# A change to a kernel

A Trainium2 kernel in Tile for eight cores. Each change is traced through the code before it is run; then its result is given, and at the end why.

## The inputs

From the reference program:

~~~python
D_MODEL = 1024
BATCH = 1
SEQ = 1024
DEPTH = 2
N_META = 16
N_MIXERS = 2
N_ATTN_LAYERS = (DEPTH + N_MIXERS - 1) // N_MIXERS
N_REC_LAYERS = DEPTH // N_MIXERS
HEAD_DIM = 128
N_Q_HEADS = D_MODEL // HEAD_DIM
N_KV_HEADS = 2
GROUP = N_Q_HEADS // N_KV_HEADS
ATTN_IN = (N_Q_HEADS + 2 * N_KV_HEADS) * HEAD_DIM
WINDOW = 128
ATTN_BLOCK = 128
ROPE_THETA = 10000.0
REC_HEAD_DIM = 128
N_REC_HEADS = D_MODEL // REC_HEAD_DIM
REC_IN = 5 * D_MODEL
REC_CHUNK = 64
D_FF = 4 * D_MODEL
EPS = 1e-6
kernel_name = "hybrid_swa_hgrn2_meta_encoder"
_drawn_inputs = setup_float32
def setup_float32(seed: int = 0) -> dict:
    key = jax.random.key(0)
    ks = jax.random.split(key, 16)
    nrm = lambda k, shape, scale: jax.random.normal(k, shape, jnp.float32) * scale
    return {
        "x": nrm(ks[0], (BATCH, SEQ, D_MODEL), 1.0),
        "meta_tokens": nrm(ks[1], (N_META, D_MODEL), 1.0),
        "mix_norm_w": 1.0 + nrm(ks[2], (DEPTH, D_MODEL), 0.02),
        "mlp_norm_w": 1.0 + nrm(ks[3], (DEPTH, D_MODEL), 0.02),
        "attn_w_in": nrm(ks[4], (N_ATTN_LAYERS, D_MODEL, ATTN_IN), D_MODEL ** -0.5),
        "attn_w_out": nrm(ks[5], (N_ATTN_LAYERS, N_Q_HEADS * HEAD_DIM, D_MODEL), (N_Q_HEADS * HEAD_DIM) ** -0.5),
        "attn_q_norm_w": 1.0 + nrm(ks[6], (N_ATTN_LAYERS, HEAD_DIM), 0.02),
        "attn_k_norm_w": 1.0 + nrm(ks[7], (N_ATTN_LAYERS, HEAD_DIM), 0.02),
        "attn_sink": nrm(ks[8], (N_ATTN_LAYERS, N_Q_HEADS), 0.5),
        "rec_w_in": nrm(ks[9], (N_REC_LAYERS, D_MODEL, REC_IN), D_MODEL ** -0.5),
        "rec_w_out": nrm(ks[10], (N_REC_LAYERS, D_MODEL, D_MODEL), D_MODEL ** -0.5),
        "rec_lb_fwd": nrm(ks[11], (DEPTH, D_MODEL), 0.5),
        "rec_lb_bwd": nrm(ks[12], (DEPTH, D_MODEL), 0.5),
        "rec_out_norm_w": 1.0 + nrm(ks[13], (N_REC_LAYERS, REC_HEAD_DIM), 0.02),
        "mlp_w_up": nrm(ks[14], (DEPTH, D_MODEL, D_FF), D_MODEL ** -0.5),
        "mlp_w_down": nrm(ks[15], (DEPTH, D_FF, D_MODEL), D_FF ** -0.5),
    }
def setup_float32(seed=0):
    import zlib
    import numpy as np
    out = dict(_drawn_inputs(seed))
    spreads = {}
    factors = {'mix_norm_w': 4.807,
     'attn_q_norm_w': 8.0,
     'attn_k_norm_w': 8.0,
     'attn_sink': 8.0,
     'rec_lb_fwd': 5.987,
     'rec_lb_bwd': 5.963,
     'rec_out_norm_w': 20.901,
     'mlp_norm_w': 7.107}
    for name, (base, spread) in spreads.items():
        noise = np.random.default_rng([zlib.crc32(name.encode()), seed]).standard_normal(out[name].shape)
        drawn = base * np.exp(spread * noise) if base else spread * noise
        out[name] = __import__('jax').numpy.asarray(drawn.astype(out[name].dtype))
    for name, factor in factors.items():
        out[name] = (out[name] * factor).astype(out[name].dtype)
    return out
def setup_inputs():
    return {k: jnp.asarray(v).astype(jnp.bfloat16) for k, v in setup_float32(0).items()}
~~~

## The kernel

This version passes the check below. Parts that the changes do not touch are left out, as marked.

~~~python
import ml_dtypes
import numpy as np
from concourse import bass, mybir
F32, BF, HF = mybir.dt.float32, mybir.dt.bfloat16, mybir.dt.float16
ACT, ALU = mybir.ActivationFunctionType, mybir.AluOpType
AX = mybir.AxisListType
EPS = 1e-6
NEG = -1e30
ALL = [list(range(8))]
def input_shard_spec():
    return {}
def _tables():
    bf = ml_dtypes.bfloat16
    inv = 10000.0 ** (-np.arange(0, 128, 2, dtype=np.float64) / 128)
    ang = np.arange(1040, dtype=np.float64)[:, None] * inv[None, :]
    cos = np.concatenate([np.cos(ang), np.cos(ang)], 1).T
    sin = np.concatenate([np.sin(ang), np.sin(ang)], 1).T
    cs = np.zeros((8, 2, 128, 400), np.float32)
    mask = np.full((8, 128, 400), NEG, np.float32)
    a = np.arange(128)
    for c in range(8):
        blocks = [(c - 1) % 8, (c + 1) % 8, c]
        pos = np.concatenate([16 + 128 * b + a for b in blocks] + [np.arange(16)])
        cs[c, 0], cs[c, 1] = cos[:, pos], sin[:, pos]
        if c > 0:
            mask[c, :, 0:128] = np.where(a[:, None] <= a[None, :], 0.0, NEG)
        if c < 7:
            mask[c, :, 128:256] = np.where(a[None, :] <= a[:, None], 0.0, NEG)
        mask[c, :, 256:400] = 0.0
    mm = np.zeros((64, 144), np.float32)
    m = np.arange(64) % 16
    mm[:, :128] = np.where(a[None, :] <= 112 + m[:, None], 0.0, NEG)
    sel = (np.arange(64)[:, None] // 16 == np.arange(4)[None, :]).astype(np.float32)
    rot = np.zeros((128, 128), np.float32)
    rot[np.arange(64) + 64, np.arange(64)] = -1.0
    rot[np.arange(64), np.arange(64) + 64] = 1.0
    ident = np.eye(128, dtype=np.float32)
    q64 = np.arange(64)
    same = a[:, None] // 32 == q64[None, :] // 16
    rec = np.zeros((8, 137), np.float32)
    for c in range(8):
        m = rec[c, :128].reshape(8, 8, 2)
        for j in range(8):
            for i in range(8):
                m[j, i, 0] = j < i < c
                m[j, i, 1] = c < i < j
        rec[c, 128 + c] = 0.0 if c == 0 else -30000.0
        rec[c, 136] = c == 0
    blk = (a[:, None] // 16) == (a[None, :] // 16)
    mf = (blk & (a[None, :] >= a[:, None])).astype(np.float32)
    mb = (blk & (a[None, :] <= a[:, None])).astype(np.float32)
    return dict(
        cs=cs, mask=mask.astype(bf), mm=mm.astype(bf), sel=sel,
        mats=np.stack([ident, rot, np.ones((128, 128)), mf, mb], 1).astype(bf),
        half=np.stack([ident, rot], 1).astype(np.float16),
        halves=np.concatenate([same & (a[:, None] % 32 < 16), same & (a[:, None] % 32 >= 16)], 1).astype(bf),
        scanm=np.tile(np.concatenate([np.arange(512) % 128 != 0, np.arange(64) % 16 != 0]).astype(np.float32), (128, 1)),
        rec=np.repeat(rec[:, None, :], 128, 1),
    )
def kernel(tc, ins, outs):
    nc = tc.nc
    V, S, G, T = nc.vector, nc.scalar, nc.gpsimd, nc.tensor
    dma = nc.sync.dma_start
    pid = nc.sync.partition_id()
    tabs = {k: nc.inline_tensor(v, name="tab_" + k) for k, v in _tables().items()}
    with (
        tc.tile_pool(name="const", bufs=1) as cp,
        tc.tile_pool(name="wring", bufs=8) as wp,
        tc.tile_pool(name="keep", bufs=1) as kp,
        tc.psum_pool(name="ps", bufs=8) as pp,
    ):
        def psum(shape, dt=F32):
            return pp.tile(shape, dt, tag="b", name="b")
        zeros = cp.tile([128, 512], BF, name="zeros")
        V.memset(zeros[:], 0.0)
        def psum_acc(shape):
            t = psum(shape)
            n = int(np.prod(shape[1:]))
            f = t[:] if len(shape) == 2 else t[:].rearrange("p a b -> p (a b)")
            T.matmul(f, zeros[:, 0:128], zeros[:, 0:n], start=True, stop=False, skip_group_check=True)
            return t
        def wtile(src):
            t = wp.tile([128, src.shape[1], src.shape[2]], BF, tag="w", name="w")
            dma(out=t[:], in_=src)
            return t
        S.preload_act_table_set("natural_log_exp_and_others")
        eps = cp.tile([128, 1], F32, name="eps")
        V.memset(eps[:], EPS)
        lnqs = cp.tile([128, 1], F32, name="lnqs")
        V.memset(lnqs[:], float(-0.5 * np.log(128.0)))
        def rstd_of(out, ss, n, bias=0.0):
            S.activation(out, ss, ACT.Ln, bias=eps[0 : out.shape[0], :], scale=1.0 / n)
            S.activation(out, out, ACT.Exp, scale=-0.5, bias=bias)
        hT = kp.tile([128, 8, 144], F32, name="hT")
        mats = cp.tile([128, 5, 128], BF, name="mats")
        ident, ones = mats[:, 0, :], mats[:, 2, :]
        mask_dir = [mats[:, 3, :], mats[:, 4, :]]
        half = cp.tile([128, 2, 128], HF, name="half")
        hident, rotm = half[:, 0, :], half[:, 1, :]
        vecs = cp.tile([128, 67], F32, name="vecs")
        W_MIX, W_MLP, W_QG, W_KG, W_LBF, W_LBB, W_ON = 0, 16, 32, 33, 34, 50, 66
        with tc.tile_pool(name="attn", bufs=1) as ap:
            x = ins["x"][0]
            xs = []
            for b, blk in enumerate([(pid + 7) % 8, (pid + 1) % 8, pid]):
                t = ap.tile([128, 1024], BF, name="x%d" % b)
                dma(out=t[:], in_=x[bass.ds(blk * 128, 128), :])
                xs.append(t)
            xm = ap.tile([16, 1024], BF, name="xm")
# ... lines 110 to 114 left out
            rows = ap.tile([67, 128], BF, name="rows")
# ... lines 116 to 126 left out
            cs = ap.tile([128, 2, 400], F32, name="cs")
            dma(out=cs[:], in_=tabs["cs"][bass.ds(pid, 1), :, :, :].rearrange("o t p n -> p (o t) n"))
            wq = [wtile(w_in[:, :, 0:512]), wtile(w_in[:, :, 512:1024])]
            mask = ap.tile([128, 400], BF, name="mask")
            dma(out=mask[:], in_=tabs["mask"][bass.ds(pid, 1), :, :].rearrange("o p n -> p (o n)"))
            mmask = ap.tile([64, 144], BF, name="mmask")
            dma(out=mmask[:], in_=tabs["mm"][:, :])
            sel = ap.tile([64, 4], F32, name="sel")
            dma(out=sel[:], in_=tabs["sel"][:, :])
            sinkb = ap.tile([128, 8], BF, name="sinkb")
            dma(out=sinkb[:], in_=ins["attn_sink"][0:1, :].partition_broadcast(128))
            ss = ap.tile([128, 4], F32, name="ss")
            V.memset(ss[:], 1.0)
            for b in (2, 3, 0, 1):
                n = xs[b].shape[0]
                junk = ap.tile([128, 1024], BF, tag="junk", name="junk", bufs=2)
# ... lines 143 to 148 left out
            rstd = ap.tile([128, 4], F32, name="rstd")
            rstd_of(rstd[:], ss[:], 1024)
            xh = []
            for b in range(4):
                n = xs[b].shape[0]
                t = ap.tile([n, 1024], HF, name="xh%d" % b)
# ... lines 155 to 159 left out
            hnT = ap.tile([128, 8, 400], HF, name="hnT")
# ... lines 161 to 170 left out
            kT = ap.tile([128, 2, 400], HF, name="kT")
            qT = ap.tile([128, 8, 144], HF, name="qT")
            def qk_sq(p, nh, n, bias):
                sq = ap.tile([128, 432], BF, tag="qksq", name="qksq", bufs=3)[:, 0 : nh * n]
                S.activation(sq, p, ACT.Square)
                return sq
            def qk_norm(p, sq, gain, nh, n, bias):
                pss = psum([128, nh * n])
                T.matmul(pss[:], ones, sq, start=True, stop=True)
                rs = ap.tile([128, 432], F32, tag="qkr", name="qkr", bufs=2)[:, 0 : nh * n]
                rstd_of(rs, pss[:], 128, bias)
                g = ap.tile([128, 432], HF, tag="qkg", name="qkg", bufs=3)[:, 0 : nh * n]
                V.scalar_tensor_tensor(out=g, in0=p, scalar=gain, in1=rs, op0=ALU.mult, op1=ALU.mult)
                return g
            def qk_rope(g, out, nh, n, ctab, stab):
                pr = psum([128, nh * n])
                T.matmul(pr[:], rotm, g, start=True, stop=True)
                t1 = ap.tile([128, 432], F32, tag="qk1", name="qk1", bufs=2)[:, 0 : nh * n]
                t2 = ap.tile([128, 432], F32, tag="qk2", name="qk2", bufs=2)[:, 0 : nh * n]
                sh = lambda v: v.rearrange("p (h n) -> p h n", h=nh)
                bc = lambda v: v.unsqueeze(1).broadcast_to([128, nh, n])
                G.tensor_tensor(sh(t1), sh(g), bc(ctab), ALU.mult)
                V.tensor_tensor(sh(t2), sh(pr[:]), bc(stab), ALU.mult)
                V.tensor_tensor(out, sh(t1), sh(t2), ALU.add)
            vb = ap.tile([128, 3, 256], BF, name="vb")
            vm = ap.tile([16, 256], BF, name="vm")
            GAIN_K, GAIN_Q = vecs[:, W_KG : W_KG + 1], vecs[:, W_QG : W_QG + 1]
            def k_mm(g):
                p = psum([128, 400])
                for ko in range(8):
                    T.matmul(p[:], wkv[:, ko, 128 * g : 128 * g + 128], hnT[:, ko, :], start=ko == 0, stop=ko == 7)
                return p[:], qk_sq(p[:], 1, 400, 0.0)
            def v_mm(b):
                n = xs[b].shape[0]
                p = psum([128, 256])
                for ko in range(8):
                    T.matmul(p[0:n, :], hnT[:, ko, 128 * b : 128 * b + n], wkv[:, ko, 256:512], start=ko == 0, stop=ko == 7)
                V.tensor_copy(vb[:, b, :] if b < 3 else vm[:], p[0:n, :])
            def q_mm(i):
                p = psum([128, 2, 144])
                for h in (2 * i, 2 * i + 1):
                    for ko in range(8):
                        T.matmul(p[:, h % 2, :], wq[h // 4][:, ko, 128 * (h % 4) : 128 * (h % 4) + 128],
                                 hnT[:, ko, 256:400], start=ko == 0, stop=ko == 7)
                f = p[:].rearrange("p h n -> p (h n)")
                return f, qk_sq(f, 2, 144, lnqs[:])
# ... lines 217 to 240 left out
            def residual(half):
                p = psum([128, 4, 144], BF)
                for i in range(4):
                    ko = 4 * half + i
                    T.transpose(p[:, i, 0:128], xs[2][:, 128 * ko : 128 * ko + 128], ident)
                    T.transpose(p[:, i, 128:144], xm[:, 128 * ko : 128 * ko + 128], ident[0:16, 0:16])
                V.tensor_copy(hT[:, 4 * half : 4 * half + 4, :], p[:])
# ... lines 248 to 250 left out
            qm = ap.tile([128, 8, 16], HF, name="qm")
# ... lines 252 to 254 left out
            sink = ap.tile([128, 8], F32, name="sink")
            nsink = ap.tile([128, 8], F32, name="nsink")
            V.tensor_copy(sink[:], sinkb[:])
            V.tensor_scalar(nsink[:], sinkb[:], -1.0, None, ALU.mult)
            oT = ap.tile([128, 8, 144], BF, name="oT")
            def softmax(p, n, cols, sk, nsk, nh, name):
                nm = ap.tile([128, 4], F32, tag="nm" + name, name="nm", bufs=2)[0:n, 0:nh]
                den = ap.tile([128, 4], F32, tag="den" + name, name="den", bufs=2)[0:n, 0:nh]
                es = ap.tile([128, 4], F32, tag="es" + name, name="es", bufs=2)[0:n, 0:nh]
                pr = ap.tile([128, nh, cols], BF, tag="pr" + name, name="pr", bufs=2)
# ... lines 265 to 275 left out
            def scores(g):
                ph = []
                for i in range(4):
                    p = psum([128, 400])
                    T.matmul(p[:], qT[:, 4 * g + i, 0:128], kT[:, g, :], start=True, stop=False)
                    T.matmul(p[:], ident, mask[:], start=False, stop=True)
                    ph.append(p[:])
                return softmax(ph, 128, 400, sink[:, 4 * g : 4 * g + 4], nsink[:, 4 * g : 4 * g + 4], 4, "r")
            def attend(g, pr):
                pt = ap.tile([128, 3, 4, 128], BF, tag="pt", name="pt", bufs=2)
                ptm = ap.tile([16, 4, 128], BF, tag="ptm", name="ptm", bufs=2)
# ... lines 287 to 300 left out
            msk = ap.tile([64, 2, 4], F32, name="msk")
            ms = ap.tile([64, 2, 2], F32, name="ms")
# ... lines 303 to 306 left out
            def meta_scores(g):
                p = psum([64, 144])
                T.matmul(p[:], qm[:, 4 * g : 4 * g + 4, :].rearrange("p h n -> p (h n)"), kT[:, g, 256:400], start=True, stop=False)
                T.matmul(p[:], ident[0:64, 0:64], mmask[:], start=False, stop=True)
                return softmax([p[:]], 64, 144, ms[:, g, 0:1], ms[:, g, 1:2], 1, "m")
            def meta_attend(g, pr):
                p = psum([128, 2, 64], BF)
                T.transpose(p[:, 0, :], pr[0:64, 0, 0:128], ident[0:64, 0:64])
                T.transpose(p[0:16, 1, :], pr[0:64, 0, 128:144], ident[0:64, 0:64])
                mt = ap.tile([128, 64], BF, tag="mt", name="mt", bufs=2)
                mt2 = ap.tile([16, 64], BF, tag="mt2", name="mt2", bufs=2)
                V.tensor_copy(mt[:], p[:, 0, :])
                V.tensor_copy(mt2[:], p[0:16, 1, :])
                po = psum([128, 4, 16])
                T.matmul(po[:], vb[:, 2, 128 * g : 128 * g + 128], mt[:], start=True, stop=False)
                T.matmul(po[:], vm[:, 128 * g : 128 * g + 128], mt2[:], start=False, stop=True)
                S.copy(oT[:, 4 * g : 4 * g + 4, 128:144], po[:])
# ... lines 324 to 338 left out
        def feature_norm(pool, wcol, n, out):
            sq = pool.tile([128, 8, n], BF, tag="nsq", name="nsq")
            p = psum([128, n])
            for q in range(4):
                S.activation(sq[:, 2 * q : 2 * q + 2, :], hT[:, 2 * q : 2 * q + 2, 0:n], ACT.Square)
                for ko in (2 * q, 2 * q + 1):
                    T.matmul(p[:], ones, sq[:, ko, :], start=ko == 0, stop=ko == 7)
            rs = pool.tile([128, n], F32, tag="nrs", name="nrs")
            rstd_of(rs[:], p[:], 1024)
            for ko in range(8):
                V.scalar_tensor_tensor(out=out[:, ko, :], in0=hT[:, ko, 0:n], scalar=vecs[:, wcol + ko : wcol + ko + 1],
                                       in1=rs[:], op0=ALU.mult, op1=ALU.mult)
        def mlp_up(pool, wu, hn, n, bufs=3):
            z = pool.tile([128, 4, n], BF, tag="z", name="z", bufs=bufs)
            for half in range(2):
                p = psum([128, 2, n])
                for i in range(2):
                    c = 128 * (2 * half + i)
                    for ko in range(8):
                        T.matmul(p[:, i, :], wu[:, ko, c : c + 128], hn[:, ko, :], start=ko == 0, stop=ko == 7)
                r = pool.tile([128, 2, n], BF, tag="r", name="r", bufs=3)
                S.activation(r[:], p[:], ACT.Relu)
                V.tensor_tensor(z[:, 2 * half : 2 * half + 2, :], r[:], r[:], ALU.mult)
            return z
        def mlp_src(layer):
            up = ins["mlp_w_up"][layer].rearrange("(ko p) n -> p ko n", p=128)
            dn = ins["mlp_w_down"][layer].rearrange("(c k p) n -> c p k n", p=128, k=4)
            return up, dn
        with tc.tile_pool(name="mlp0", bufs=1) as mp:
            hn = mp.tile([128, 8, 144], BF, name="hn")
# ... lines 369 to 371 left out
            def down(c, z):
                wd = wtile(dn[c])
                for f in range(8):
                    for kk in range(4):
                        T.matmul(acc[f // 3][:, f % 3, :], wd[:, kk, 128 * f : 128 * f + 128], z[:, kk, :],
                                 start=False, stop=c == 7 and kk == 3, skip_group_check=True)
# ... lines 378 to 386 left out
        om = kp.tile([128, 8, 128], BF, name="om")
        with tc.tile_pool(name="rec", bufs=1) as rp:
            w_rec = ins["rec_w_in"][0].rearrange("(ko p) n -> p ko n", p=128)
            rec_w = lambda t, hh: wtile(w_rec[:, :, 1024 * t + 512 * hh : 1024 * t + 512 * hh + 512])
            scanm = rp.tile([128, 576], F32, name="scanm")
            dma(out=scanm[:], in_=tabs["scanm"][:, :])
            halves = rp.tile([128, 128], BF, name="halves")
            dma(out=halves[:], in_=tabs["halves"][:, :])
            rtab = rp.tile([128, 137], F32, name="rtab")
            dma(out=rtab[:], in_=tabs["rec"][bass.ds(pid, 1), :, :].rearrange("o p n -> p (o n)"))
            lb = rp.tile([128, 2, 2, 8], F32, name="lb")
# ... lines 398 to 407 left out
            KA_SZ, KB_SZ = 5 * 512 + 64, 3 * 512 + 128
            KA = [rp.tile([128, KA_SZ], BF, name="KA%d" % d) for d in range(2)]
            KB = [rp.tile([128, KB_SZ], BF, name="KB%d" % d) for d in range(2)]
            for d in range(2):
                G.memset(KA[d][:], 0.0)
                G.memset(KB[d][:], 0.0)
            mine = rp.tile([128, 8, 144], BF, name="mine")
            feature_norm(rp, W_MIX + 8, 144, mine)
            send = rp.tile([128, 2080], BF, name="send")
            recv = rp.tile([128, 8, 2080], BF, name="recv")
            logs = rp.tile([128, 2, 8], F32, name="logs")
            flat = lambda v: v.rearrange("p h n -> p (h n)")
            r32 = lambda: rp.tile([128, 4, 128], F32, tag="r32", name="r32", bufs=4)
            r16 = lambda name, bufs: rp.tile([128, 4, 128], BF, tag=name, name=name, bufs=bufs)
            def proj_wide(t, hh, evac):
                w = rec_w(t, hh)
                for half in range(2):
                    p = psum([128, 2, 144])
                    for i in range(2):
                        c = 128 * (2 * half + i)
                        for ko in range(8):
                            T.matmul(p[:, i, :], w[:, ko, c : c + 128], mine[:, ko, :], start=ko == 0, stop=ko == 7)
                    evac(half, p)
            def proj(t, hh):
                w = rec_w(t, hh)
                p = psum([128, 4, 128])
                for i in range(4):
                    for ko in range(8):
                        T.matmul(p[:, i, :], w[:, ko, 128 * i : 128 * i + 128], mine[:, ko, 0:128], start=ko == 0, stop=ko == 7)
                return p
            S.preload_act_table_set("sigmoid_and_others")
            UNITS = ((0, 0), (1, 0), (0, 1), (1, 1))
            sig = {}
            sigm = rp.tile([128, 8, 16], F32, name="sigm")
            for d, hh in UNITS:
                s = rp.tile([128, 4, 128], F32, name="sig%d%d" % (d, hh))
                sig[d, hh] = s
                def gates(half, p):
                    S.activation(s[:, 2 * half : 2 * half + 2, :], p[:, :, 0:128], ACT.Sigmoid)
                    o = 4 * hh + 2 * half
                    S.activation(sigm[:, o : o + 2, :], p[:, :, 128:144], ACT.Sigmoid)
# ... lines 449 to 453 left out
            vtok = rp.tile([128, 8, 128], BF, name="vtok")
            vmt = rp.tile([16, 8, 128], BF, name="vmt")
            for hh in range(2):
                vT = rp.tile([128, 4, 144], BF, tag="vT", name="vT", bufs=1)
# ... lines 458 to 465 left out
            um = rp.tile([128, 8, 128], BF, name="um")
            g_, k_ = {}, {}
            qc = rp.tile([128, 2, 8, 128], BF, name="qc")
            last = lambda v: v[:, :, 127:128].broadcast_to([128, 4, 128])
            def totals(d, hh):
                hs = slice(4 * hh, 4 * hh + 4)
# ... lines 472 to 479 left out
                g = f
                S.activation(g[:], f[:], ACT.Ln)
                cum = r32()
                V.tensor_tensor_scan(flat(cum[:]), scanm[:, 0:512], flat(g[:]), 0.0, ALU.mult, ALU.add)
# ... lines 484 to 496 left out
                g_[d, hh], k_[d, hh] = g, k
# ... lines 498 to 505 left out
                out = send[:, 1024 * d + 512 * hh : 1024 * d + 512 * hh + 512].rearrange("p (h n) -> p h n", h=4)
                if d == 1:
                    S.copy(out, pu[:])
                    return
                m = rp.tile([128, 4, 4, 16], F32, tag="m", name="m", bufs=2)
                gm, cm, tm, km = (m[:, i] for i in range(4))
                S.activation(gm, sigm[:, hs, :], ACT.Ln)
                V.tensor_tensor_scan(flat(cm), scanm[:, 512:576], flat(gm), 0.0, ALU.mult, ALU.add)
                V.tensor_tensor(tm, cm[:, :, 15:16].broadcast_to([128, 4, 16]), cm, ALU.subtract)
                S.activation(tm, tm, ACT.Exp)
                V.tensor_scalar(km, sigm[:, hs, :], -1.0, 1.0, ALU.mult, ALU.add)
                kcm = rp.tile([128, 4, 16], BF, tag="kcm", name="kcm", bufs=2)
                V.tensor_tensor(kcm[:], km, tm, ALU.mult)
                p = psum([16, 4, 128], BF)
                for i in range(4):
                    T.transpose(p[:, i, :], kcm[:, i, :], ident)
                kmt = rp.tile([16, 4, 128], BF, tag="kmt", name="kmt", bufs=2)
                V.tensor_copy(kmt[:], p[:])
                p = psum([128, 4, 128])
                for i in range(4):
                    T.matmul(p[:, i, :], kmt[:, i, :], vmt[:, 4 * hh + i, :], start=True, stop=True)
                S.copy(um[:, hs, :], p[:])
                dm = rp.tile([128, 4], F32, tag="dm", name="dm", bufs=2)
                S.activation(dm[:], logs[:, 0, hs], ACT.Exp)
                V.tensor_scalar(dm[:], dm[:], rtab[:, 136:137], None, ALU.mult)
                for i in range(4):
                    V.scalar_tensor_tensor(out=out[:, i, :], in0=um[:, 4 * hh + i, :], scalar=dm[:, i : i + 1],
                                           in1=pu[:, i, :], op0=ALU.mult, op1=ALU.add)
            for d, hh in UNITS:
                totals(d, hh)
            logf = logs[:].rearrange("p d h -> p (d h)")
            V.tensor_copy(send[:, 2048:2064], logf)
            V.tensor_tensor(send[:, 2064:2080], logf, send[:, 2048:2064], ALU.subtract)
            with tc.collective(replica_groups=ALL, shared_outs=[recv[:]], sems=1) as cc:
                inc = cc.remote_dma_broadcast_einops(recv[:], send[:], remote_sem=cc.sems[0], repeat="R p f -> S p R f")
                cc.wait_inc(cc.sems[0], inc, acquire=[recv[:]])
            zq = [proj(0, hh) for hh in range(2)]
            zg = [proj(4, hh) for hh in range(2)]
            e4_, i4_, sm_, t32_ = {}, {}, {}, {}
            for d, hh in UNITS:
# ... lines 546 to 550 left out
                e4, i4 = r16("e4", 4), r16("i4", 4)
                S.activation(e4[:], g_[d, hh][:], ACT.Exp)
                S.activation(i4[:], g_[d, hh][:], ACT.Exp, scale=-1.0)
                sm = rp.tile([128, 288], F32, tag="sm", name="sm", bufs=4)
                T4, P4, T16 = sm[:, 0:128], sm[:, 128:256], sm[:, 256:288]
                V.tensor_copy(T4, g[:, :, 3 if fw else 0])
# ... lines 557 to 559 left out
                V.tensor_copy(p4s[:, :, order[1]], t4s[:, :, order[0]])
                for n in (2, 3):
                    V.tensor_tensor(p4s[:, :, order[n]], p4s[:, :, order[n - 1]], t4s[:, :, order[n - 1]], ALU.add)
                V.tensor_tensor(T16, p4s[:, :, order[3]], t4s[:, :, order[3]], ALU.add)
                S.activation(sm[:], sm[:], ACT.Exp)
                t32 = rp.tile([128, 4, 4], F32, tag="t32", name="t32", bufs=4)
                t16h = T16.rearrange("p (h b e) -> p h b e", h=4, e=2)
                V.tensor_tensor(t32[:], t16h[:, :, :, 0], t16h[:, :, :, 1], ALU.mult)
                e4_[d, hh], i4_[d, hh], sm_[d, hh], t32_[d, hh] = e4, i4, sm, t32
            S.preload_act_table_set("sigmoid_and_others")
            def silu(p, hh, name, gain=None):
                s = r32()
                S.activation(s[:], p[:], ACT.Sigmoid)
                o = rp.tile([128, 4, 128], BF, name="%s%d" % (name, hh))
                if gain is None:
                    V.tensor_tensor(o[:], s[:], p[:], ALU.mult)
                else:
                    V.scalar_tensor_tensor(out=o[:], in0=s[:], scalar=gain, in1=p[:], op0=ALU.mult, op1=ALU.mult)
                return o
# ... lines 579 to 582 left out
            for d, hh in UNITS:
# ... lines 584 to 586 left out
                T4, P4, T16 = sm[:, 0:128], sm[:, 128:256], sm[:, 256:288]
                def diag_a(base, n):
                    v = KA[d][:, base : base + 516 * n].rearrange("p (n y) -> p n y", y=516)[:, :, 0:512]
                    return v.rearrange("p n (b y) -> p n b y", y=16)[:, :, :, 0:4]
# ... lines 591 to 598 left out
                k16 = KA[d][:, 2048:2560] if fw else KA[d][:, 0:512]
                def diag_b(base, n):
                    v = KB[d][:, base : base + 544 * n].rearrange("p (n y) -> p n y", y=544)[:, :, 0:512]
                    return v.rearrange("p n (h y) -> p n h y", y=128)[:, :, :, 0:32]
# ... lines 603 to 608 left out
                V.tensor_tensor(kd[:, :, :, 16 * far : 16 * far + 16], k16v[:, b0 : b0 + 3, :, far, :],
                                t16v[:, b0 : b0 + 3, :, near].unsqueeze(3).broadcast_to([128, 3, 4, 16]), ALU.mult)
                S.copy(kd[:, :, :, 16 * near : 16 * near + 16], k16v[:, b0 : b0 + 3, :, near, :])
                for m in (1, 2):
# ... lines 613 to 617 left out
                    V.tensor_tensor(diag_b(o, n), diag_b(i, n),
# ... lines 619 to 624 left out
                V.tensor_tensor(qcv, q[hh][:], qcv, ALU.mult)
# ... lines 626 to 630 left out
                V.tensor_tensor(q2v[:, :, second, :], q1v[:, :, second, :],
# ... lines 632 to 648 left out
                pmm[d, hh] = rp.tile([128, 4, 64], BF, name="pmm%d%d" % (d, hh))
                V.tensor_tensor(pmm[d, hh][:], pm[:], halves[:, 64 * d : 64 * d + 64].unsqueeze(1).broadcast_to([128, 4, 64]), ALU.mult)
                bm[d, hh] = rp.tile([128, 4, 96], BF, name="bm%d%d" % (d, hh))
                S.copy(bm[d, hh][:], pb[:])
            lg = rp.tile([128, 8, 16], F32, name="lg")
            V.tensor_tensor(lg[:], recv[:, :, 2048:2064], recv[:, :, 2064:2080], ALU.add)
            dec = rp.tile([128, 8, 8], F32, name="dec")
            for hh in range(2):
                hs = slice(4 * hh, 4 * hh + 4)
                prod = r32()[:].rearrange("p h n -> p (h n)").rearrange("p (j h x) -> p j h x", j=8, h=4)
                V.tensor_tensor(prod, lg[:].rearrange("p i (d h) -> p h (i d)", d=2)[:, hs].unsqueeze(1).broadcast_to([128, 8, 4, 16]),
                                rtab[:, 0:128].rearrange("p (j x) -> p j x", j=8).unsqueeze(2).broadcast_to([128, 8, 4, 16]), ALU.mult)
                V.tensor_reduce(dec[:, :, hs], prod, AX.X, ALU.add)
            V.tensor_tensor(dec[:], dec[:], rtab[:, 128:136].unsqueeze(2).broadcast_to([128, 8, 8]), ALU.add)
            S.activation(dec[:], dec[:], ACT.Exp)
            pv_, pt_ = V.partition_id(), T.partition_id()
            V.tensor_copy(recv[:, bass.ds(pv_, 1), 0:1024], um[:].rearrange("p h n -> p (h n)").unsqueeze(1))
# ... lines 666 to 679 left out
            for j in range(8):
                qs = rp.tile([128, 8, 128], BF, tag="qsj", name="qsj", bufs=2)
                dv = (pv_ * -1 + (j + 7)) // 8
                dt = (pt_ * -1 + (j + 7)) // 8
                for h in range(8):
                    V.tensor_scalar(qs[:, h, :], qc[:, bass.ds(dv, 1), h, :].rearrange("p o n -> p (o n)"),
                                    dec[:, j, h : h + 1], None, ALU.mult)
                    T.matmul(po[h // 4][:, h % 4, :], recv[:, j, bass.ds(dt * 1024 + 128 * h, 128)], qs[:, h, :],
                             start=False, stop=j == 7, skip_group_check=True)
# ... lines 689 to 707 left out
        with tc.tile_pool(name="mlp1", bufs=1) as mp:
            hn = mp.tile([128, 8, 128], BF, name="hn1")
            feature_norm(mp, W_MLP + 8, 128, hn)
            hi = mp.tile([128, 8, 128], BF, name="hi")
            lo = mp.tile([128, 8, 128], BF, name="lo")
# ... lines 713 to 717 left out
            for half in range(2):
# ... lines 719 to 729 left out
                y = mp.tile([128, 512], BF, name="y%d" % half)
                S.copy(y[:, 0:256], acc[:, 0:256])
                V.tensor_copy(y[:, 256:512], acc[:, 256:512])
                yall = mp.tile([128, 8, 512], BF, name="yall%d" % half)
# ... lines 734 to 738 left out
~~~

## The check

Each version is built for the chip and then run in the instruction-level simulator with its race detector on. The run must end, and the outputs must be finite and agree with the reference within bounds. A version can fail by a data race, a semaphore race, a deadlock, NaN or inf, wrong values, a read of memory that it has not written, or a refusal by the build. The simulator fills memory that was never written with NaN and refuses most reads of bytes that still belong to an earlier tile. Tile gives a tile its slot at its first write; tiles of one tag take their slots in the order in which the code first writes them, while other ready work may be reordered; a deadlock over slots is found when the kernel is built. The race detector takes semaphore waits and drains, with what follows from them, as order. Queue order serves between TensorE's matmuls and transposes, except in the row-tile case below; on another engine it does not order a compute instruction's write after an earlier compute instruction's read, whatever the distance. It also counts as data races, when nothing orders them, two engines on one PSUM bank and 32-partition quadrant, reads included; two matmuls from different row tiles of one tiling mode into one bank and quadrant; and two Pool instructions in which different Q7 cores both read or both write the same 16 partitions, the cores being counted from each operand's start partition. A wait on an engine's compute instruction covers its earlier compute instructions. Most reads of SBUF or PSUM bytes last written under another tensor's name are refused, padding included.

## Change 1, to the kernel above

~~~diff
--- before.py
+++ after.py
@@ -37,15 +37,8 @@
     ident = np.eye(128, dtype=np.float32)
     q64 = np.arange(64)
     same = a[:, None] // 32 == q64[None, :] // 16
-    rec = np.zeros((8, 137), np.float32)
-    for c in range(8):
-        m = rec[c, :128].reshape(8, 8, 2)
-        for j in range(8):
-            for i in range(8):
-                m[j, i, 0] = j < i < c
-                m[j, i, 1] = c < i < j
-        rec[c, 128 + c] = 0.0 if c == 0 else -30000.0
-        rec[c, 136] = c == 0
+    first = np.zeros((8, 128, 1), np.float32)
+    first[0] = 1.0
     blk = (a[:, None] // 16) == (a[None, :] // 16)
     mf = (blk & (a[None, :] >= a[:, None])).astype(np.float32)
     mb = (blk & (a[None, :] <= a[:, None])).astype(np.float32)
@@ -54,8 +47,8 @@
         mats=np.stack([ident, rot, np.ones((128, 128)), mf, mb], 1).astype(bf),
         half=np.stack([ident, rot], 1).astype(np.float16),
         halves=np.concatenate([same & (a[:, None] % 32 < 16), same & (a[:, None] % 32 >= 16)], 1).astype(bf),
-        scanm=np.tile(np.concatenate([np.arange(512) % 128 != 0, np.arange(64) % 16 != 0]).astype(np.float32), (128, 1)),
-        rec=np.repeat(rec[:, None, :], 128, 1),
+        scanm=np.tile(np.concatenate([np.arange(512) % 128 != 0, np.arange(128) % 16 != 0]).astype(np.float32), (128, 1)),
+        first=first,
     )
 def kernel(tc, ins, outs):
     nc = tc.nc
@@ -65,7 +58,7 @@
     tabs = {k: nc.inline_tensor(v, name="tab_" + k) for k, v in _tables().items()}
     with (
         tc.tile_pool(name="const", bufs=1) as cp,
-        tc.tile_pool(name="wring", bufs=8) as wp,
+        tc.tile_pool(name="wring", bufs=10) as wp,
         tc.tile_pool(name="keep", bufs=1) as kp,
         tc.psum_pool(name="ps", bufs=8) as pp,
     ):
@@ -92,6 +85,12 @@
             S.activation(out, ss, ACT.Ln, bias=eps[0 : out.shape[0], :], scale=1.0 / n)
             S.activation(out, out, ACT.Exp, scale=-0.5, bias=bias)
         hT = kp.tile([128, 8, 144], F32, name="hT")
+        KA_SZ, KB_SZ = 5 * 512 + 64, 3 * 512 + 128
+        KA = [kp.tile([128, KA_SZ], BF, name="KA%d" % d) for d in range(2)]
+        KB = [kp.tile([128, KB_SZ], BF, name="KB%d" % d) for d in range(2)]
+        for d in range(2):
+            G.memset(KA[d][:], 0.0)
+            G.memset(KB[d][:], 0.0)
         mats = cp.tile([128, 5, 128], BF, name="mats")
         ident, ones = mats[:, 0, :], mats[:, 2, :]
         mask_dir = [mats[:, 3, :], mats[:, 4, :]]
@@ -388,12 +387,12 @@
         with tc.tile_pool(name="rec", bufs=1) as rp:
             w_rec = ins["rec_w_in"][0].rearrange("(ko p) n -> p ko n", p=128)
             rec_w = lambda t, hh: wtile(w_rec[:, :, 1024 * t + 512 * hh : 1024 * t + 512 * hh + 512])
-            scanm = rp.tile([128, 576], F32, name="scanm")
+            scanm = rp.tile([128, 640], F32, name="scanm")
             dma(out=scanm[:], in_=tabs["scanm"][:, :])
             halves = rp.tile([128, 128], BF, name="halves")
             dma(out=halves[:], in_=tabs["halves"][:, :])
-            rtab = rp.tile([128, 137], F32, name="rtab")
-            dma(out=rtab[:], in_=tabs["rec"][bass.ds(pid, 1), :, :].rearrange("o p n -> p (o n)"))
+            isfirst = rp.tile([128, 1], F32, name="isfirst")
+            dma(out=isfirst[:], in_=tabs["first"][bass.ds(pid, 1), :, :].rearrange("o p n -> p (o n)"))
             lb = rp.tile([128, 2, 2, 8], F32, name="lb")
             for d in range(2):
                 o = (W_LBF, W_LBB)[d]
@@ -405,16 +404,12 @@
                 S.activation(a, a, ACT.Exp, scale=-1.0)
                 V.tensor_scalar(b, a, -1.0, 1.0, ALU.mult, ALU.add)
                 V.tensor_scalar(a, a, 1e-8, None, ALU.max)
-            KA_SZ, KB_SZ = 5 * 512 + 64, 3 * 512 + 128
-            KA = [rp.tile([128, KA_SZ], BF, name="KA%d" % d) for d in range(2)]
-            KB = [rp.tile([128, KB_SZ], BF, name="KB%d" % d) for d in range(2)]
-            for d in range(2):
-                G.memset(KA[d][:], 0.0)
-                G.memset(KB[d][:], 0.0)
             mine = rp.tile([128, 8, 144], BF, name="mine")
             feature_norm(rp, W_MIX + 8, 144, mine)
-            send = rp.tile([128, 2080], BF, name="send")
-            recv = rp.tile([128, 8, 2080], BF, name="recv")
+            send = rp.tile([128, 8, 260], BF, name="send")
+            recv = rp.tile([128, 8, 260], BF, name="recv")
+            ssend = rp.tile([128, 8, 2, 128], BF, name="ssend")
+            srecv = rp.tile([128, 8, 2, 128], BF, name="srecv")
             logs = rp.tile([128, 2, 8], F32, name="logs")
             flat = lambda v: v.rearrange("p h n -> p (h n)")
             r32 = lambda: rp.tile([128, 4, 128], F32, tag="r32", name="r32", bufs=4)
@@ -463,12 +458,11 @@
                     T.transpose(pm[:, i, :], vT[:, i, 128:144], ident)
                 V.tensor_copy(vtok[:, 4 * hh : 4 * hh + 4, :], p[:])
                 V.tensor_copy(vmt[:, 4 * hh : 4 * hh + 4, :], pm[:])
-            um = rp.tile([128, 8, 128], BF, name="um")
-            g_, k_ = {}, {}
+            um0 = rp.tile([128, 8, 128], BF, name="um0")
+            g_, k_, cum_, kct_ = {}, {}, {}, {}
             qc = rp.tile([128, 2, 8, 128], BF, name="qc")
             last = lambda v: v[:, :, 127:128].broadcast_to([128, 4, 128])
-            def totals(d, hh):
-                hs = slice(4 * hh, 4 * hh + 4)
+            def gate(d, hh):
                 f = sig[d, hh]
                 for i in range(4):
                     h = 4 * hh + i
@@ -477,10 +471,14 @@
                         V.tensor_scalar(sigm[:, h, :], sigm[:, h, :], lb[:, d, 1, h : h + 1], lb[:, d, 0, h : h + 1], ALU.mult, ALU.add)
                 k = r16("k", 4)
                 G.tensor_scalar(k[:], f[:], -1.0, 1.0, ALU.mult, ALU.add)
-                g = f
-                S.activation(g[:], f[:], ACT.Ln)
+                S.activation(f[:], f[:], ACT.Ln)
+                g_[d, hh], k_[d, hh] = f, k
                 cum = r32()
-                V.tensor_tensor_scan(flat(cum[:]), scanm[:, 0:512], flat(g[:]), 0.0, ALU.mult, ALU.add)
+                V.tensor_tensor_scan(flat(cum[:]), scanm[:, 0:512], flat(f[:]), 0.0, ALU.mult, ALU.add)
+                cum_[d, hh] = cum
+            def carry_keys(d, hh):
+                hs = slice(4 * hh, 4 * hh + 4)
+                cum, g, k = cum_[d, hh], g_[d, hh], k_[d, hh]
                 V.tensor_copy(logs[:, d, hs], cum[:, :, 127])
                 if d == 0:
                     k_in = r32()
@@ -494,7 +492,6 @@
                 S.activation(ek[:], k_in[:], ACT.Exp)
                 V.tensor_tensor(ek[:], ek[:], k[:], ALU.mult)
                 S.activation(qc[:, d, hs, :], q_in[:], ACT.Exp)
-                g_[d, hh], k_[d, hh] = g, k
                 p = psum([128, 4, 128], BF)
                 for i in range(4):
                     T.transpose(p[:, i, :], ek[:, i, :], ident)
@@ -503,69 +500,77 @@
                 pu = psum([128, 4, 128])
                 for i in range(4):
                     T.matmul(pu[:, i, :], kct[:, i, :], vtok[:, 4 * hh + i, :], start=True, stop=True)
-                out = send[:, 1024 * d + 512 * hh : 1024 * d + 512 * hh + 512].rearrange("p (h n) -> p h n", h=4)
+                out = send[:, hs, 128 * d : 128 * d + 128]
                 if d == 1:
-                    S.copy(out, pu[:])
+                    V.tensor_copy(out, pu[:])
                     return
-                m = rp.tile([128, 4, 4, 16], F32, tag="m", name="m", bufs=2)
-                gm, cm, tm, km = (m[:, i] for i in range(4))
-                S.activation(gm, sigm[:, hs, :], ACT.Ln)
-                V.tensor_tensor_scan(flat(cm), scanm[:, 512:576], flat(gm), 0.0, ALU.mult, ALU.add)
-                V.tensor_tensor(tm, cm[:, :, 15:16].broadcast_to([128, 4, 16]), cm, ALU.subtract)
+                S.activation(dm[:, hs], logs[:, 0, hs], ACT.Exp)
+                for i in range(4):
+                    h = 4 * hh + i
+                    V.scalar_tensor_tensor(out=out[:, i, :], in0=um0[:, h, :], scalar=dm[:, h : h + 1],
+                                           in1=pu[:, i, :], op0=ALU.mult, op1=ALU.add)
+            m = rp.tile([128, 4, 8, 16], F32, name="m")
+            gm, cm, tm, km = (m[:, i] for i in range(4))
+            dm = rp.tile([128, 8], F32, name="dm")
+            def meta_state():
+                S.activation(gm, sigm[:], ACT.Ln)
+                V.tensor_scalar(km, sigm[:], -1.0, 1.0, ALU.mult, ALU.add)
+                V.tensor_tensor_scan(flat(cm), scanm[:, 512:640], flat(gm), 0.0, ALU.mult, ALU.add)
+                V.tensor_tensor(tm, cm[:, :, 15:16].broadcast_to([128, 8, 16]), cm, ALU.subtract)
                 S.activation(tm, tm, ACT.Exp)
-                V.tensor_scalar(km, sigm[:, hs, :], -1.0, 1.0, ALU.mult, ALU.add)
-                kcm = rp.tile([128, 4, 16], BF, tag="kcm", name="kcm", bufs=2)
+                kcm = rp.tile([128, 8, 16], BF, name="kcm")
                 V.tensor_tensor(kcm[:], km, tm, ALU.mult)
-                p = psum([16, 4, 128], BF)
-                for i in range(4):
-                    T.transpose(p[:, i, :], kcm[:, i, :], ident)
-                kmt = rp.tile([16, 4, 128], BF, tag="kmt", name="kmt", bufs=2)
+                p = psum([16, 8, 128], BF)
+                for h in range(8):
+                    T.transpose(p[:, h, :], kcm[:, h, :], ident)
+                kmt = rp.tile([16, 8, 128], BF, name="kmt")
                 V.tensor_copy(kmt[:], p[:])
-                p = psum([128, 4, 128])
-                for i in range(4):
-                    T.matmul(p[:, i, :], kmt[:, i, :], vmt[:, 4 * hh + i, :], start=True, stop=True)
-                S.copy(um[:, hs, :], p[:])
-                dm = rp.tile([128, 4], F32, tag="dm", name="dm", bufs=2)
-                S.activation(dm[:], logs[:, 0, hs], ACT.Exp)
-                V.tensor_scalar(dm[:], dm[:], rtab[:, 136:137], None, ALU.mult)
-                for i in range(4):
-                    V.scalar_tensor_tensor(out=out[:, i, :], in0=um[:, 4 * hh + i, :], scalar=dm[:, i : i + 1],
-                                           in1=pu[:, i, :], op0=ALU.mult, op1=ALU.add)
-            for d, hh in UNITS:
-                totals(d, hh)
-            logf = logs[:].rearrange("p d h -> p (d h)")
-            V.tensor_copy(send[:, 2048:2064], logf)
-            V.tensor_tensor(send[:, 2064:2080], logf, send[:, 2048:2064], ALU.subtract)
-            with tc.collective(replica_groups=ALL, shared_outs=[recv[:]], sems=1) as cc:
-                inc = cc.remote_dma_broadcast_einops(recv[:], send[:], remote_sem=cc.sems[0], repeat="R p f -> S p R f")
-                cc.wait_inc(cc.sems[0], inc, acquire=[recv[:]])
-            zq = [proj(0, hh) for hh in range(2)]
-            zg = [proj(4, hh) for hh in range(2)]
+                for hh in range(2):
+                    p = psum([128, 4, 128])
+                    for i in range(4):
+                        T.matmul(p[:, i, :], kmt[:, 4 * hh + i, :], vmt[:, 4 * hh + i, :], start=True, stop=True)
+                    V.tensor_scalar(um0[:, 4 * hh : 4 * hh + 4, :], p[:], isfirst[:, 0:1], None, ALU.mult)
             e4_, i4_, sm_, t32_ = {}, {}, {}, {}
-            for d, hh in UNITS:
+            def block_sums(d, hh):
                 fw = d == 0
                 g = g_[d, hh][:].rearrange("p h (b r) -> p (h b) r", r=4)
                 for r in (1, 2, 3):
                     a, b = (r, r - 1) if fw else (3 - r, 4 - r)
                     V.tensor_tensor(g[:, :, a], g[:, :, a], g[:, :, b], ALU.add)
-                e4, i4 = r16("e4", 4), r16("i4", 4)
-                S.activation(e4[:], g_[d, hh][:], ACT.Exp)
-                S.activation(i4[:], g_[d, hh][:], ACT.Exp, scale=-1.0)
                 sm = rp.tile([128, 288], F32, tag="sm", name="sm", bufs=4)
                 T4, P4, T16 = sm[:, 0:128], sm[:, 128:256], sm[:, 256:288]
-                V.tensor_copy(T4, g[:, :, 3 if fw else 0])
+                G.tensor_copy(T4, g[:, :, 3 if fw else 0])
                 t4s, p4s = (v.rearrange("p (b s) -> p b s", s=4) for v in (T4, P4))
                 order = (0, 1, 2, 3) if fw else (3, 2, 1, 0)
                 G.memset(p4s[:, :, order[0]], 0.0)
-                V.tensor_copy(p4s[:, :, order[1]], t4s[:, :, order[0]])
+                G.tensor_copy(p4s[:, :, order[1]], t4s[:, :, order[0]])
                 for n in (2, 3):
-                    V.tensor_tensor(p4s[:, :, order[n]], p4s[:, :, order[n - 1]], t4s[:, :, order[n - 1]], ALU.add)
-                V.tensor_tensor(T16, p4s[:, :, order[3]], t4s[:, :, order[3]], ALU.add)
+                    G.tensor_tensor(p4s[:, :, order[n]], p4s[:, :, order[n - 1]], t4s[:, :, order[n - 1]], ALU.add)
+                G.tensor_tensor(T16, p4s[:, :, order[3]], t4s[:, :, order[3]], ALU.add)
+                sm_[d, hh] = sm
+            def block_exps(d, hh):
+                e4, i4 = r16("e4", 4), r16("i4", 4)
+                sm = sm_[d, hh]
+                S.activation(i4[:], g_[d, hh][:], ACT.Exp, scale=-1.0)
                 S.activation(sm[:], sm[:], ACT.Exp)
+                S.activation(e4[:], g_[d, hh][:], ACT.Exp)
                 t32 = rp.tile([128, 4, 4], F32, tag="t32", name="t32", bufs=4)
-                t16h = T16.rearrange("p (h b e) -> p h b e", h=4, e=2)
-                V.tensor_tensor(t32[:], t16h[:, :, :, 0], t16h[:, :, :, 1], ALU.mult)
-                e4_[d, hh], i4_[d, hh], sm_[d, hh], t32_[d, hh] = e4, i4, sm, t32
+                t16h = sm[:, 256:288].rearrange("p (h b e) -> p h b e", h=4, e=2)
+                G.tensor_tensor(t32[:], t16h[:, :, :, 0], t16h[:, :, :, 1], ALU.mult)
+                e4_[d, hh], i4_[d, hh], t32_[d, hh] = e4, i4, t32
+            for u in UNITS:
+                gate(*u)
+            meta_state()
+            for u in UNITS:
+                carry_keys(*u)
+            logv = logs[:].rearrange("p d h -> p h d")
+            V.tensor_copy(send[:, :, 256:258], logv)
+            V.tensor_tensor(send[:, :, 258:260], logv, send[:, :, 256:258], ALU.subtract)
+            zq = [proj(0, hh) for hh in range(2)]
+            zg = [proj(4, hh) for hh in range(2)]
+            for u in UNITS:
+                block_sums(*u)
+                block_exps(*u)
             S.preload_act_table_set("sigmoid_and_others")
             def silu(p, hh, name, gain=None):
                 s = r32()
@@ -580,7 +585,7 @@
             sg = [silu(zg[hh], hh, "sg", vecs[:, W_ON : W_ON + 1]) for hh in range(2)]
             S.preload_act_table_set("natural_log_exp_and_others")
             am, pmm, bm = {}, {}, {}
-            for d, hh in UNITS:
+            def intra(d, hh):
                 fw = d == 0
                 k, e4, i4 = flat(k_[d, hh][:]), flat(e4_[d, hh][:]), flat(i4_[d, hh][:])
                 sm = sm_[d, hh]
@@ -606,29 +611,29 @@
                 near, far = (1, 0) if fw else (0, 1)
                 b0 = 0 if fw else 1
                 kd = diag_b(0 if fw else 32, 3)
-                V.tensor_tensor(kd[:, :, :, 16 * far : 16 * far + 16], k16v[:, b0 : b0 + 3, :, far, :],
+                G.tensor_tensor(kd[:, :, :, 16 * far : 16 * far + 16], k16v[:, b0 : b0 + 3, :, far, :],
                                 t16v[:, b0 : b0 + 3, :, near].unsqueeze(3).broadcast_to([128, 3, 4, 16]), ALU.mult)
-                S.copy(kd[:, :, :, 16 * near : 16 * near + 16], k16v[:, b0 : b0 + 3, :, near, :])
+                G.tensor_copy(kd[:, :, :, 16 * near : 16 * near + 16], k16v[:, b0 : b0 + 3, :, near, :])
                 for m in (1, 2):
                     n = 3 - m
                     if fw:
                         o, i, a = 512 * m, 512 * (m - 1), m
                     else:
                         o, i, a = 32 + 32 * m, 512 + 32 + 32 * m, 1
-                    V.tensor_tensor(diag_b(o, n), diag_b(i, n),
+                    G.tensor_tensor(diag_b(o, n), diag_b(i, n),
                                     t32v[:, a : a + n, :].unsqueeze(3).broadcast_to([128, n, 4, 32]), ALU.mult)
                 by = lambda v, y: v.rearrange("p (b y) -> p b y", y=y)
                 q0 = e4
                 q1, q2 = (flat(r16("qs%d" % i, 2)[:]) for i in (1, 2))
                 V.tensor_tensor(q0, flat(q[hh][:]), e4, ALU.mult)
                 qcv = qc[:, d, 4 * hh : 4 * hh + 4, :]
-                V.tensor_tensor(qcv, q[hh][:], qcv, ALU.mult)
+                G.tensor_tensor(qcv, q[hh][:], qcv, ALU.mult)
                 V.tensor_tensor(by(q1, 4), by(q0, 4), P4.unsqueeze(2).broadcast_to([128, 128, 4]), ALU.mult)
                 q1v, q2v = (v.rearrange("p (b e y) -> p b e y", e=2, y=16) for v in (q1, q2))
                 t16q = T16.rearrange("p (b e) -> p b e", e=2)
                 first, second = (0, 1) if fw else (1, 0)
                 S.copy(q2v[:, :, first, :], q1v[:, :, first, :])
-                V.tensor_tensor(q2v[:, :, second, :], q1v[:, :, second, :],
+                G.tensor_tensor(q2v[:, :, second, :], q1v[:, :, second, :],
                                 t16q[:, :, first].unsqueeze(2).broadcast_to([128, 16, 16]), ALU.mult)
                 pa, pm, pb = psum([128, 4, 128]), psum([128, 4, 64]), psum([128, 4, 96])
                 pos = lambda v: v.rearrange("p (i s r) -> p i s r", s=4, r=4)
@@ -650,19 +655,28 @@
                 V.tensor_tensor(pmm[d, hh][:], pm[:], halves[:, 64 * d : 64 * d + 64].unsqueeze(1).broadcast_to([128, 4, 64]), ALU.mult)
                 bm[d, hh] = rp.tile([128, 4, 96], BF, name="bm%d%d" % (d, hh))
                 S.copy(bm[d, hh][:], pb[:])
-            lg = rp.tile([128, 8, 16], F32, name="lg")
-            V.tensor_tensor(lg[:], recv[:, :, 2048:2064], recv[:, :, 2064:2080], ALU.add)
-            dec = rp.tile([128, 8, 8], F32, name="dec")
-            for hh in range(2):
-                hs = slice(4 * hh, 4 * hh + 4)
-                prod = r32()[:].rearrange("p h n -> p (h n)").rearrange("p (j h x) -> p j h x", j=8, h=4)
-                V.tensor_tensor(prod, lg[:].rearrange("p i (d h) -> p h (i d)", d=2)[:, hs].unsqueeze(1).broadcast_to([128, 8, 4, 16]),
-                                rtab[:, 0:128].rearrange("p (j x) -> p j x", j=8).unsqueeze(2).broadcast_to([128, 8, 4, 16]), ALU.mult)
-                V.tensor_reduce(dec[:, :, hs], prod, AX.X, ALU.add)
-            V.tensor_tensor(dec[:], dec[:], rtab[:, 128:136].unsqueeze(2).broadcast_to([128, 8, 8]), ALU.add)
-            S.activation(dec[:], dec[:], ACT.Exp)
-            pv_, pt_ = V.partition_id(), T.partition_id()
-            V.tensor_copy(recv[:, bass.ds(pv_, 1), 0:1024], um[:].rearrange("p h n -> p (h n)").unsqueeze(1))
+            with tc.collective(replica_groups=ALL, shared_outs=[recv[:]], sems=1) as cc:
+                inc = cc.remote_dma_broadcast_einops(recv[:], send[:], remote_sem=cc.sems[0], rearrange="R p S f -> S p R f")
+                for u in UNITS:
+                    intra(*u)
+                cc.wait_inc(cc.sems[0], inc, acquire=[recv[:]])
+            lg = rp.tile([128, 8, 2], F32, name="lg")
+            V.tensor_tensor(lg[:], recv[:, :, 256:258], recv[:, :, 258:260], ALU.add)
+            S.activation(lg[:], lg[:], ACT.Exp)
+            for d in range(2):
+                st = rp.tile([128, 8, 128], F32, tag="st", name="st", bufs=2)
+                seq = range(8) if d == 0 else range(7, -1, -1)
+                V.memset(st[:, seq[0], :], 0.0)
+                V.tensor_copy(st[:, seq[1], :], recv[:, seq[0], 128 * d : 128 * d + 128])
+                for a, b in zip(seq[1:], seq[2:]):
+                    V.scalar_tensor_tensor(out=st[:, b, :], in0=st[:, a, :], scalar=lg[:, a, d : d + 1],
+                                           in1=recv[:, a, 128 * d : 128 * d + 128], op0=ALU.mult, op1=ALU.add)
+                S.copy(ssend[:, :, d, :], st[:])
+            with tc.collective(replica_groups=ALL, shared_outs=[srecv[:]], sems=1) as cc:
+                inc = cc.remote_dma_broadcast_einops(
+                    srecv[:].rearrange("p r d n -> p r (d n)"), ssend[:].rearrange("p s d n -> p s (d n)"),
+                    remote_sem=cc.sems[0], rearrange="R p S f -> S p R f")
+                cc.wait_inc(cc.sems[0], inc, acquire=[srecv[:]])
             po = []
             for hh in range(2):
                 p = psum_acc([128, 4, 128])
@@ -677,15 +691,11 @@
                                  start=False, stop=False, skip_group_check=True)
                         T.matmul(o[:, 32:128] if d == 0 else o[:, 0:96], v, bm[d, hh][:, c, :],
                                  start=False, stop=False, skip_group_check=True)
-            for j in range(8):
-                qs = rp.tile([128, 8, 128], BF, tag="qsj", name="qsj", bufs=2)
-                dv = (pv_ * -1 + (j + 7)) // 8
-                dt = (pt_ * -1 + (j + 7)) // 8
-                for h in range(8):
-                    V.tensor_scalar(qs[:, h, :], qc[:, bass.ds(dv, 1), h, :].rearrange("p o n -> p (o n)"),
-                                    dec[:, j, h : h + 1], None, ALU.mult)
-                    T.matmul(po[h // 4][:, h % 4, :], recv[:, j, bass.ds(dt * 1024 + 128 * h, 128)], qs[:, h, :],
-                             start=False, stop=j == 7, skip_group_check=True)
+            for h in range(8):
+                o = po[h // 4][:, h % 4, :]
+                T.matmul(o, um0[:, h, :], qc[:, 0, h, :], start=False, stop=False, skip_group_check=True)
+                for d in range(2):
+                    T.matmul(o, srecv[:, h, d, :], qc[:, d, h, :], start=False, stop=d == 1, skip_group_check=True)
             for hh in range(2):
                 p = po[hh]
                 sq = r16("osq", 2)
~~~

### Trace

1. The hunks, in order.
 - `_tables`: the `rec` table goes; `first` [8,128,1] arrives; `scanm` grows from 576 to 640 columns.
 - `wring`: 8 to 10 slots of 8 KiB.
 - `KA`, `KB` and their `G.memset` move from `rp` to `kp`.
 - `rtab` becomes `isfirst` [128,1].
 - `send`, `recv` become [128,8,260]; `ssend`, `srecv` [128,8,2,128] are new.
 - `totals` splits into `gate` and `carry_keys`; `cum_` keeps the scan result, an `r32` tile, between them.
 - The meta part becomes `meta_state`, writing `um0`; `m`, `dm`, `kcm`, `kmt` cover eight heads.
 - The first exchange moves to after the projections and wraps `intra`.
 - `block_sums`/`block_exps` split a loop and move several V operations to G.
 - `intra` moves some V and S work to G.
 - The decay matrix is replaced by a sequential state scan and a second exchange.
 - The final matmuls use `um0` and `srecv`.

2. Tables. Is the longer `scanm` consistent? 512 + 128 = 640 columns. `scanm[:, 512:640]` serves `flat(gm)`, where `gm` is `m[:, i]` of [128,8,16], so 128 columns with a zero every 16. `first[0] = 1.0`, and `bass.ds(pid, 1)` selects [1,128,1], rearranged to [128,1]. Both agree with their tiles.

3. Space. `wring` gains 2 x 8192 = 16384 bytes. `send` and `recv` fall from 4160 + 33280 = 37440 bytes to 8320, and `ssend` plus `srecv` add 8192. `st` adds 2 x 4096; `qsj` gives back 4096. KA and KB are 2 x (2624 + 1664) x 2 = 17152 bytes and now also live during attention. In the rec phase the net is near zero. In the attention phase growth is 33536 bytes; the printed `ap` tiles come to roughly 75 KiB, plus 80 KiB of ring and about 30 KiB of keep and const, against about 208 KiB usable as the Trainium skill gives. Unseen tiles prevent an exact total, but no overflow follows.

4. `r32` ring, from its definition: `r32 = lambda: rp.tile([128, 4, 128], F32, tag="r32", name="r32", bufs=4)`. The diff shows this line as unchanged context. Four slots serve every `r32()` tile.
 In the old `totals`, `cum = r32()` was made and consumed inside one call, so one unit's `cum` and its temporaries shared the four slots before the next unit needed one.
 In the new order the driver is `for u in UNITS: gate(*u)`, then `meta_state()`, then `for u in UNITS: carry_keys(*u)`.
 - gate(0,0): `cum = r32()`, written by `V.tensor_tensor_scan(flat(cum[:]), ...)`: slot 0.
 - gate(1,0): slot 1.
 - gate(0,1): slot 2.
 - gate(1,1): slot 3. The ring is full.
 Each is stored by `cum_[d, hh] = cum`. Its readers all lie in `carry_keys`, beginning with `V.tensor_copy(logs[:, d, hs], cum[:, :, 127])`.

5. carry_keys(0,0) takes `cum = cum_[0,0]`, and then, with d == 0, `k_in = r32()`. This is the fifth tile of the tag. Could one of the four be free when `k_in` is first written?
 - `cum(0,0)`: `k_in` is the exponent of the carry keys, `S.activation(ek[:], k_in[:], ACT.Exp)`. The lines that fill it are left out. The printed sources at hand are `cum` and `last(...)`, a helper that broadcasts column 127 of a [128,4,128] tile; the decay from a position to the block end is the total minus `cum`. The instruction that first writes `k_in` therefore reads `cum(0,0)`. Its slot is released only after that read, while the write needs the slot first.
 - `cum(1,0)`: it is released only after carry_keys(1,0) has used it. Either that unit's `k_in` is a further `r32()` tile, first written after `k_in(0,0)` in tag order, or it reuses `cum(1,0)` and is then read by the activation that writes `ek(1,0)`.
 - `cum(0,1)` and `cum(1,1)`: the same argument, with (0,1) taking its own `k_in = r32()`.

6. Does reordering open a way out in the reuse case? `ek` is a temporary made per unit; its allocation is left out, but the next printed line is `V.tensor_tensor(ek[:], ek[:], k[:], ALU.mult)`, so it is a tile written per unit. If the units share a tag, `ek(1,0)` is first written after `ek(0,0)`, and `ek(0,0)` needs `k_in(0,0)`. So `cum(1,0)` stays held whichever way the hidden else branch is written. Reordering other ready work, such as the `logs` copies or `meta_state`, ends none of the four lifetimes.
 The cycle is: first write of `k_in(0,0)` -> free `r32` slot -> release of some `cum` -> a reader of that `cum` that is, or follows, the first write of `k_in(0,0)`.

7. Another user of the tag: `silu` calls `s = r32()` only after all of this and frees nothing earlier. `meta_state` uses `m`, not `r32`. The ring is therefore full of tiles whose last readers lie ahead.

8. Other rings. `k = r16("k", 4)`: four units, four slots, read later in `intra` with no further `k`. `sm`, `t32` and `e4` have four slots and four units each. No second excess is found.

9. `meta_state` engines: `p = psum([16, 8, 128], BF)` is 2048 bytes per partition, exactly one bank. `um0` is written by V from PSUM, scaled by `isfirst[:, 0:1]`, so cores 1 to 7 hold zeros. `dm` is written by `S.activation(dm[:, hs], logs[:, 0, hs], ACT.Exp)` before `scalar=dm[:, h : h + 1]`. Every byte has a writer before its read.

10. Moves to G. Does any new Pool operand lie in PSUM, which the Trainium skill's PSUM page forbids? `sm`, `g`, `k16v`, `t16v`, `diag_b`, `qcv`, `q1v`, `q2v`, `t32` are SBUF tiles. `V.tensor_copy(out, pu[:])` reads PSUM on V. None is illegal by its memory, and all start at partition 0, so each Q7 core keeps its own 16 partitions.

11. Exchanges. `send` columns 0:128 and 128:256 are written per direction by `carry_keys`, 256:260 by the two log lines: 260 per head, all filled. `ssend[:, :, d, :]` is filled for d = 0 and 1. Core h collects head h from all cores, scans forward as `st[b] = lg[a] * st[a] + recv[a]`, backward with `seq` reversed, and returns the state for each source core. At the first trip, a = seq[1] = 1 and b = 2: state 2 is lg1 * recv0 + recv1, the prefix wanted. At the last, a = 6 and b = 7. The meta state enters core 0's total through `dm` and core 0's own output through `um0`. The values look right.

12. Weighing. The arithmetic of the new exchange holds up. The `r32` ring does not: four `cum` tiles fill four slots before `k_in` asks for a fifth, and every release lies behind that first write. This holds on every schedule and is met when slots are assigned, at the build, before anything runs. The forecast is a deadlock over slots; the only reservation is the unseen lines that fill `k_in`.

Verdict before the run: it deadlocks (chance of passing: 5 in 100).

### Result

The version deadlocked.

~~~text
concourse.bass_interp.DeadlockException: Deadlock detected!
Tile r32_1811 (needed by I-1812, InstTensorTensor from kernel.py::485) is waiting for a slot of tag 'r32' (without tag= or offset=, a tile's tag is its name) of pool 'rec' (bufs=4); all of that tag's slots are held by r32_1747, r32_1756, r32_1769, r32_1778.
Tile w_2764 (needed by I-2765, InstDMACopy from kernel.py::77) is waiting for a slot of tag 'w' (without tag= or offset=, a tile's tag is its name) of pool 'wring' (bufs=10); all of that tag's slots are held by w_1904, w_1939, w_1974, w_2009, w_2487, w_2489, w_2592, w_2635, w_2678, w_2721.
If the tiles on a line above must be live at the same time, raise bufs= for their tag or give some of them another tag.
Core 0, ins I-1814, InstActivation from kernel.py::492 deadlocked waiting for instruction I-1812, InstTensorTensor from kernel.py::485 to complete in instruction I-1814
Core 0, ins I-1815, InstTensorTensor from kernel.py::493 deadlocked waiting for instruction I-1814, InstActivation from kernel.py::492 to complete in instruction I-1815
Core 0, ins I-1818, InstMatmult from kernel.py::497 deadlocked waiting for instruction I-1815, InstTensorTensor from kernel.py::493 to complete in instruction I-1818
Core 0, ins I-1819, InstMatmult from kernel.py::497 deadlocked waiting for instruction I-1815, InstTensorTensor from kernel.py::493 to complete in instruction I-1819
Core 0, ins I-1819, InstMatmult from kernel.py::497 deadlocked waiting for instruction I-1818, InstMatmult from kernel.py::497 to start in instruction I-1819
Core 0, ins I-1820, InstMatmult from kernel.py::497 deadlocked waiting for instruction I-1819, InstMatmult from kernel.py::497 to start in instruction I-1820
Core 0, ins I-1821, InstMatmult from kernel.py::497 deadlocked waiting for
~~~

## Trying a fix

Steps 4 and 5 found this fault: r32_1747, r32_1756, r32_1769 and r32_1778 are the four `cum` tiles and r32_1811 is the first `k_in`. w_2764 is a consequence. The repair keeps `cum` within one unit; moving its scan into `carry_keys` needs no more space.

~~~diff
--- before.py
+++ after.py
@@ -474,10 +474,9 @@
                 S.activation(f[:], f[:], ACT.Ln)
                 g_[d, hh], k_[d, hh] = f, k
-                cum = r32()
-                V.tensor_tensor_scan(flat(cum[:]), scanm[:, 0:512], flat(f[:]), 0.0, ALU.mult, ALU.add)
-                cum_[d, hh] = cum
             def carry_keys(d, hh):
                 hs = slice(4 * hh, 4 * hh + 4)
-                cum, g, k = cum_[d, hh], g_[d, hh], k_[d, hh]
+                g, k = g_[d, hh], k_[d, hh]
+                cum = r32()
+                V.tensor_tensor_scan(flat(cum[:]), scanm[:, 0:512], flat(g[:]), 0.0, ALU.mult, ALU.add)
                 V.tensor_copy(logs[:, d, hs], cum[:, :, 127])
                 if d == 0:
~~~

Each `cum` is again first written directly before its own unit's temporaries, as in the passing kernel, so four `r32` slots suffice. `g_[d, hh]` is the same tile after `Ln`, and `block_sums` changes it only later, so the scan gives the same values. No byte of SBUF is added, which matters because the larger `wring` takes up most of what the smaller `recv` freed. The remaining risk is a fault in the exchanges or the Pool moves that the deadlock hid. Chance of passing: 82 in 100.

The patched version passed the check.

The run confirms the cause and the patch, which cures the fault; it was not run on a chip. The exchanges and the Pool moves stand, and `wring` keeps its ten slots. What goes is one part of the split: the scans no longer all precede `meta_state` in the code, and `cum_` is left unused. Keeping `cum` within one unit is one repair and not the only one the rule allows: raising `bufs` in the `r32` line is another place to mend, and no run tested it.

## Why change 1 failed

A tile of a tag needs a free slot at its first write, and a slot comes free only after the last use of the tile that holds it. The check states the first half and its message the need for enough `bufs`. Before the change `totals` made and finished `cum` within one unit, so four `r32` slots never had to hold the `cum` tiles of all `UNITS` together with a temporary.

On a chip. The build stops while the instructions are being ordered, so no program exists and nothing reaches a chip.

The trace in hindsight. Steps 4 and 5 decided it, and both hold.

Step 8 holds: the message also lists tag `w`, but the patched version keeps its ten slots and passes, so that line is no second excess. Step 3's "rec phase the net is near zero" holds too: `wring` adds 16384 bytes, `st` less `qsj` adds 4096, and `send`, `recv`, `ssend`, `srecv` save 20928; `rtab`, `lg` and `dec` save about 1250 more and the wider `scanm` adds 256, while `m` and `kmt` double in size but drop from two slots to one. The sum is about 1.4 KiB less, and the patch adds nothing to it.

Steps 5 and 6 rested on left-out lines for what fills `k_in` and for `ek`; I-1812 as an `InstTensorTensor` fits the guess about `k_in`, and the four holders in the message show that no `cum` was free; the allocation of `ek` stays unseen.

To carry over. When a per-unit function is split into passes over all units, recount each tag's tiles that stay live between the passes, plus the temporaries of the same tag that the second pass must write before it can free the first of them, against its `bufs`.
